# A change to a kernel

A Trainium2 kernel in raw Bass for eight cores. Each change is traced through the code before it is run; then its result is given, and at the end why.

## The inputs

From the reference program:

~~~python
D_MODEL = 1024
BATCH = 32
SEQ = 2048
DEPTH = 1
HEAD_DIM = 64
N_HEADS = D_MODEL // HEAD_DIM
NSA_HEADS = N_HEADS // 2
SB_HEADS = N_HEADS - NSA_HEADS
NSA_KV_GROUPS = 2
NSA_REP = NSA_HEADS // NSA_KV_GROUPS
CMP_BLOCK = 32
CMP_STRIDE = 16
CMP_HIDDEN = 256
SEL_BLOCK = 64
SEL_TOP = 8
SEL_QBLK = 32
WINDOW = 512
QBLK = 128
N_BUCKETS = 32
MAX_DISTANCE = 128
D_FF = 2816
CONV_WIDTH = 3
EPS = 1e-6
NEG_INF = -1e30
FORCED_BONUS = 1e6
NSA_WIDTH = NSA_HEADS * HEAD_DIM
SB_WIDTH = SB_HEADS * HEAD_DIM
KV_WIDTH = NSA_KV_GROUPS * HEAD_DIM
GATE_WIDTH = NSA_HEADS * 3
IN_SPLIT_SIZES = (NSA_WIDTH, KV_WIDTH, KV_WIDTH, KV_WIDTH, KV_WIDTH, KV_WIDTH, KV_WIDTH,
                  GATE_WIDTH, SB_WIDTH, SB_WIDTH, SB_WIDTH)
IN_COLS = sum(IN_SPLIT_SIZES)
def setup_inputs(seed: int = 0) -> dict:
    key = jax.random.key(seed)
    ks = jax.random.split(key, 24)
    f32 = jnp.float32
    L = DEPTH
    def normal(k, shape, scale):
        return jax.random.normal(k, shape, f32) * scale
    def gain(k, shape):
        return 1.0 + 0.02 * jax.random.normal(k, shape, f32)
    return {
        'x': normal(ks[0], (BATCH, SEQ, D_MODEL), 1.0),
        'norm1_w': gain(ks[1], (L, D_MODEL)),
        'w_in': normal(ks[2], (L, D_MODEL, IN_COLS), D_MODEL ** -0.5),
        'cmp_pos_k': normal(ks[3], (L, CMP_BLOCK, HEAD_DIM), 0.1),
        'cmp_pos_v': normal(ks[4], (L, CMP_BLOCK, HEAD_DIM), 0.1),
        'cmp_k_w1': normal(ks[5], (L, CMP_BLOCK * HEAD_DIM, CMP_HIDDEN), (CMP_BLOCK * HEAD_DIM) ** -0.5),
        'cmp_k_w2': normal(ks[6], (L, CMP_HIDDEN, HEAD_DIM), CMP_HIDDEN ** -0.5),
        'cmp_v_w1': normal(ks[7], (L, CMP_BLOCK * HEAD_DIM, CMP_HIDDEN), (CMP_BLOCK * HEAD_DIM) ** -0.5),
        'cmp_v_w2': normal(ks[8], (L, CMP_HIDDEN, HEAD_DIM), CMP_HIDDEN ** -0.5),
        'gate_b': normal(ks[9], (L, GATE_WIDTH), 0.01),
        'nsa_out_norm_w': gain(ks[10], (L, NSA_WIDTH)),
        'sb_out_norm_w': gain(ks[11], (L, SB_WIDTH)),
        'w_out': normal(ks[12], (L, D_MODEL, D_MODEL), D_MODEL ** -0.5),
        'norm2_w': gain(ks[13], (L, D_MODEL)),
        'w_up': normal(ks[14], (L, D_MODEL, 2 * D_FF), D_MODEL ** -0.5),
        'conv_w': normal(ks[15], (L, CONV_WIDTH, 2 * D_FF), CONV_WIDTH ** -0.5),
        'conv_b': normal(ks[16], (L, 2 * D_FF), 0.01),
        'w_down': normal(ks[17], (L, D_FF, D_MODEL), D_FF ** -0.5),
        'rel_bias': normal(ks[18], (N_BUCKETS, NSA_HEADS), 0.1),
        'final_norm_w': gain(ks[19], (D_MODEL,)),
    }
~~~

## The kernel

This version passes the check below. Parts that the changes do not touch are left out, as marked.

~~~python
import numpy as np
from contextlib import ExitStack
import concourse.bass as bass
import concourse.mybir as mybir
from concourse.bass_utils import run_bass_kernel_spmd
F32 = mybir.dt.float32
BF16 = mybir.dt.bfloat16
AF = mybir.ActivationFunctionType
ALU = mybir.AluOpType
AX = mybir.AxisListType
T = 2048
D = 1024
DFF = 2816
NCORE = 8
NEG = -30000.0
EPS = 1e-6
ENGS = ['pe', 'act', 'dve', 'pool', 'sp']
CH = 4096
NWS = 5
class Task:
    def __init__(self, eng, prio, grp, cost, r, w, ops):
        self.eng, self.prio, self.grp, self.cost, self.r, self.w, self.ops = eng, prio, grp, cost, r, w, ops
        self.nbytes = 0
def _hpush(h, x):
    h.append(x)
    i = len(h) - 1
    while i > 0:
        p = (i - 1) // 2
        if h[p] <= h[i]:
            break
        h[p], h[i] = h[i], h[p]
        i = p
# ... lines 33 to 130 left out
class Sched:
    def __init__(self):
        self.prog = {e: [] for e in ENGS}
        self.cnt = {e: 0 for e in ENGS}
        self.seen = {e: {} for e in ENGS}
        self.lastw = {}
        self.readers = {}
        self.dcnt = {}
        self.targets = {e: set() for e in ENGS}
        self.rec = None
        self.prio = 0.0
        self.grp = 0
    def _collect(self, r, w):
        deps = set()
        for k in r:
            deps.update(self.lastw.get(k, ()))
        for k in w:
            deps.update(self.lastw.get(k, ()))
            deps.update(self.readers.get(k, ()))
        return deps
# ... lines 151 to 165 left out
    def _record(self, opid, r, w):
        for k in r:
            self.readers.setdefault(k, set()).add(opid)
        for k in w:
            self.lastw[k] = {opid}
            self.readers[k] = set()
    def brk(self):
        self.grp += 1
    def fence(self, old, new):
        if self.rec is not None:
            self.rec.append(Task('fence', self.prio, self.grp, 0.0, set(), set(old) | set(new), [(tuple(old), tuple(new))]))
            return
        deps = self._collect((), list(old) + list(new))
        for k in new:
            self.lastw[k] = set(deps)
            self.readers[k] = set()
# ... lines 182 to 197 left out
    def dma(self, eng, out, in_, slot, r=(), w=(), nbytes=262144):
        if self.rec is not None:
            t = Task(eng, self.prio, self.grp, 0.55 if eng == 'pool' else 0.06, set(r), set(w), [(out, in_, slot, r, w)])
            t.nbytes = nbytes
            self.rec.append(t)
            self.brk()
            return
        waits = self._waits(eng, self._collect(r, w))
        n = self.dcnt.get(slot, 0) + 1
        self.dcnt[slot] = n
        src = ('dma', slot)
        self.prog[eng].append((waits, (lambda e, o=out, i=in_: e.dma_start(out=o, in_=i)), (src, n)))
        self._record((src, n), r, w)
    def flush(self):
# ... lines 212 to 236 left out
    def emit(self, nc, st):
        sems = {}
        def getsem(key):
            if key not in sems:
                sems[key] = st.enter_context(nc.semaphore("s%d" % len(sems)))
            return sems[key]
# ... lines 243 to 246 left out
        def wait_of(src, v):
            if isinstance(src, tuple):
                return getsem(src), 16 * v
            k = rank[src][v]
            return getsem((src, k // CH)), k % CH + 1
# ... lines 252 to 266 left out
        def run(name, e):
            for ws, fn, inc in plan[name]:
                for (s, v) in ws:
                    e.wait_ge(s, v)
                if fn is not None:
                    ins = fn(e)
                    if inc is not None:
                        ins.then_inc(inc[0], inc[1])
        block = st.enter_context(nc.Block())
        @block.tensor
        def _(e):
            run('pe', e)
        @block.scalar
        def _(e):
            run('act', e)
        @block.vector
        def _(e):
            run('dve', e)
        @block.gpsimd
        def _(e):
            run('pool', e)
        @block.sync
        def _(e):
            run('sp', e)
class Arena:
    def __init__(self, t, nelem_bf16):
        self.t = t
        self.n = nelem_bf16
        self.off = 0
        self.peak = 0
    def mark(self):
        return self.off
    def release(self, m):
        self.off = m
# ... lines 301 to 322 left out
def _t5_bucket_np(dist):
    n = np.maximum(dist, 0)
    nf = np.maximum(n, 1).astype(np.float32)
    lb = 16 + (np.log(nf / 16.0) / np.log(8.0) * 16.0).astype(np.int32)
    lb = np.minimum(lb, 31)
    return np.where(n < 16, n, lb)
def _win_chunks():
    ch = []
    for c in range(4):
        ch.append(list(range(128 * c, 128 * c + 128)))
    for g in range(2):
        ch.append(list(range(512 + 64 * g, 576 + 64 * g)) + list(range(640 + 64 * g, 704 + 64 * g)))
    ch.append(list(range(768, 896)))
    ch.append(list(range(1024, 1152)))
    for c in range(8):
        ch.append(list(range(1304 + 128 * c, 1304 + 128 * c + 128)))
    return ch
TA_COLS = list(range(896, 1024)) + list(range(1152, 1280)) + list(range(1280, 1304))
TB_COLS = list(range(2328, 2840))
# ... lines 342 to 406 left out
    cp = np.stack([cw[0], cw[1], cw[2], cb], axis=1).reshape(44, 128, 4).transpose(1, 0, 2)
# ... lines 408 to 410 left out
def build_program(nseq):
    nc = bass.Bass("TRN2", target_bir_lowering=False)
    S = Sched()
    dr = {}
    def din(name, shape):
        dr[name] = nc.dram_tensor(name, list(shape), F32, kind="ExternalInput").ap()
        return dr[name]
# ... lines 418 to 450 left out
    out_d = nc.dram_tensor("out", [nseq, T, D], F32, kind="ExternalOutput").ap()
    st = ExitStack()
    NEL = 106000
    arena_t = st.enter_context(nc.sbuf_tensor("arena", [128, NEL], BF16))
    A = Arena(arena_t, NEL)
    PSA = st.enter_context(nc.psum_tensor("ps", [128, 8, 512], F32))
    PS = [PSA[:, i, :] for i in range(8)]
    def psf(b):
        return PS[b]
    def psb(b):
        return PS[b].bitcast(BF16)
    def nel(ap):
        k = 1
        for q_ in ap.shape[1:]:
            k *= q_
        return k
    def mm(out, lhsT, rhs, start, stop, r, w, skip=False, half=False):
        c_ = max(0.07, 0.00043 * nel(out)) * (0.5 if half else 1.0)
        S.op('pe', lambda e, o=out, l=lhsT, rr=rhs, s0=start, s1=stop, sk=skip: e.matmul(o, lhsT=l, rhs=rr, start=s0, stop=s1, skip_group_check=sk), r=r, w=w, cost=c_)
    def tp(out, in_, idn, r, w):
        S.op('pe', lambda e, o=out, i=in_, d=idn: e.transpose(o, i, d), r=r, w=w, cost=0.12)
    def act(out, in_, func, r, w, bias=None, scale=None, accum=None, eng='act'):
        kw = {}
        if bias is not None:
            kw['bias'] = bias
        if scale is not None:
            kw['scale'] = scale
        if accum is not None:
            kw['accum_out'] = accum
        S.op('act', lambda e, o=out, i=in_, f=func, k=kw: e.activation(out=o, in_=i, func=f, **k), r=r, w=w, cost=0.18 + 0.00084 * nel(out) + (0.2 if accum is not None else 0.0))
    def vcost(eng, out, *ins):
        per = 0.0021 if eng == 'pool' else (0.00053 if all(q_.dtype == BF16 for q_ in (out,) + ins) else 0.00106)
        return 0.16 + per * nel(out)
    def tt(eng, out, in0, in1, op, r, w):
        S.op(eng, lambda e, o=out, a=in0, b=in1, p=op: e.tensor_tensor(out=o, in0=a, in1=b, op=p), r=r, w=w, cost=vcost(eng, out, in0, in1))
    def ts(eng, out, in0, s1, s2, op0, op1, r, w):
        if s2 is None:
            S.op(eng, lambda e, o=out, a=in0, s=s1, p=op0: e.tensor_single_scalar(out=o, in_=a, scalar=s, op=p), r=r, w=w, cost=vcost(eng, out, in0))
        else:
            S.op(eng, lambda e, o=out, a=in0, x1=s1, x2=s2, p0=op0, p1=op1: e.tensor_scalar(out=o, in0=a, scalar1=x1, scalar2=x2, op0=p0, op1=p1), r=r, w=w, cost=vcost(eng, out, in0))
    def stt(eng, out, in0, scalar, in1, op0, op1, r, w):
        S.op(eng, lambda e, o=out, a=in0, s=scalar, b=in1, p0=op0, p1=op1: e.scalar_tensor_tensor(out=o, in0=a, scalar=s, in1=b, op0=p0, op1=p1), r=r, w=w, cost=vcost(eng, out, in0))
    def cp(eng, out, in_, r, w):
        if eng == 'act':
            S.op('act', lambda e, o=out, i=in_: e.copy(out=o, in_=i), r=r, w=w, cost=0.18 + 0.00084 * nel(out))
        else:
            S.op(eng, lambda e, o=out, i=in_: e.tensor_copy(out=o, in_=i), r=r, w=w, cost=vcost(eng, out, in_))
    def rsq(vec, scale, key):
        act(vec, vec, AF.Ln, [key], [key], bias=EPS, scale=scale)
        act(vec, vec, AF.Exp, [key], [key], scale=-0.5)
    def run_pipeline(items, lags):
        n = len(items)
        L = max(lags)
        for s_ in range(n + L):
            for j_, lag in enumerate(lags):
                k = s_ - lag
                if 0 <= k < n:
                    items[k][j_]()
    def run_sched(items):
        ev = {}
        for k, stages in enumerate(items):
            for (lag, prio, fn) in stages:
                ev.setdefault(k + lag, []).append((prio, k, len(ev), fn))
        for s_ in sorted(ev):
            for e_ in sorted(ev[s_], key=lambda q: q[:2]):
                e_[3]()
    def memset(eng, ap, val, w):
        S.op(eng, lambda e, a=ap, v=val: e.memset(a, v), r=(), w=w, cost=0.1 + 0.0005 * nel(ap))
    def recip(v, key):
        S.op('dve', lambda e, v=v: e.reciprocal(out=v, in_=v), r=[key], w=[key], cost=0.17 + 0.0011 * nel(v))
    def reduce_add(out, in_, r, w):
        S.op('dve', lambda e, o=out, i=in_: e.tensor_reduce(out=o, in_=i, axis=AX.X, op=ALU.add), r=r, w=w, cost=0.16 + 0.00106 * nel(in_))
    ident = A.alloc([128], BF16)
# ... lines 524 to 527 left out
    strict = A.alloc([128], BF16)
    wincorr = A.alloc([128], BF16)
    band = A.alloc([224], BF16)
    patc = A.alloc([8, 512], BF16)
    addc = A.alloc([16, 32], F32)
    corr = A.alloc([8, 256], BF16)
    vcA = A.alloc([2, 97], BF16)
    b31c = A.alloc([8], F32)
# ... lines 536 to 538 left out
    onormw = A.alloc([512], F32)
    w2k = A.alloc([2, 128], BF16)
    w2v = A.alloc([2, 64], BF16)
    cbrow = A.alloc([256], F32)
# ... lines 543 to 545 left out
    S.rec = []
    S.prio = 1.0
    def ld(eng, dst, src, slot, wkey):
        S.dma(eng, dst, src, slot=slot, r=ld_after, w=wkey if isinstance(wkey, list) else [wkey], nbytes=512 * nel(dst))
    ld_after = []
    vck = [('vc', Q) for Q in range(4)]
    S.prio = -2.0
    ld('pool', ident, cid_d, 'c0', 'ident')
    ld('sp', normw1, n1_d[0:1, :].partition_broadcast(128), 'c10', 'normw1')
    S.prio = 1.0
# ... lines 556 to 558 left out
    def init_late():
        ld_after.append(('ub0', 1))
        S.prio = 1.0
        init_consts()
        S.prio = 0.0
    m0 = A.mark()
    corg = A.alloc([8, 256], F32)
    patg = A.alloc([8, 512], F32)
    cmk = A.alloc([256], F32)
    pmk = A.alloc([512], F32)
    posT = A.alloc([32], BF16)
    posB = A.alloc([32, 64], BF16)
    m0e = A.mark()
    A.release(m0)
    def init_consts():
        ld('sp', b31c, b31_d[0:1, :].partition_broadcast(128), 'c17', 'b31c')
        ld('pool', wincorr, cwc_d, 'c3', 'wincorr')
        ld('pool', band[0:42], cbd_d, 'c4', 'band')
        ld('sp', addc.rearrange("p a b -> p (a b)"), cadd_d, 'c5', 'addc')
        ld('pool', vcA[:, 0, 65:97], covl_d, 'c6', vck)
        ld('pool', vcA[:, 1, 65:97], covl_d, 'c7', vck)
        ld('sp', onormw, on_d[0:1, 0:512].partition_broadcast(128), 'c13', 'onormw')
        ld('pool', w2k.rearrange("p a b -> p (a b)"), w2k_d.rearrange("p a b -> p (a b)"), 'c14', 'w2k')
        ld('pool', w2v.rearrange("p a b -> p (a b)"), w2v_d.rearrange("p a b -> p (a b)"), 'c15', 'w2v')
        ld('pool', posT, posT_d, 'c16', 'posT')
        ld('sp', corg.rearrange("p a b -> p (a b)"), cor_d.rearrange("p a b -> p (a b)"), 'c18', 'corg')
        ld('sp', cmk, ccm_d, 'c23', 'cmk')
        ld('sp', patg[0:42].rearrange("p a b -> p (a b)"), pat_d.rearrange("p a b -> p (a b)"), 'c19', 'patg')
        ld('sp', pmk[0:42], cpm_d, 'c24', 'pmk')
        for h in range(8):
            stt('dve', corr[:, h, :], corg[:, h, :], b31c[:, h:h + 1], cmk, ALU.subtract, ALU.add, ['corg', 'b31c', 'cmk'], ['corr'])
        for h in range(8):
            stt('dve', patc[0:42, h, :], patg[0:42, h, :], b31c[0:42, h:h + 1], pmk[0:42], ALU.subtract, ALU.add, ['patg', 'b31c', 'pmk'], ['patc'])
        cp('dve', posB, posT.unsqueeze(2).to_broadcast([128, 32, 64]), ['posT'], ['posB'])
        S.prio = 2.0
        ld('pool', tri, ctri_d, 'c1', 'tri')
        ld('pool', trix, ctrx_d, 'c20', 'trix')
        ld('pool', strict, cstr_d, 'c2', 'strict')
        ld('sp', ones2, cone_d, 'c21', 'ones2')
        ld('sp', onormT, onT_d, 'c22', 'onormT')
        ld('sp', convp.rearrange("p a b -> p (a b)"), cp_d.rearrange("p a b -> p (a b)"), 'c9', 'convp')
    S.prio = -1.0
# ... lines 601 to 606 left out
    def w_load(src):
        k = wstate['issued']
        S.dma('pool', ws[k % NWS], src, slot='ws%d' % (k % NWS), w=[('ws', k % NWS)], nbytes=262144)
        wstate['issued'] = k + 1
    def w_issue():
        k = wstate['mlp']
        if k < len(mlp_plan):
            wstate['mlp'] = k + 1
            w_load(mlp_plan[k])
    def w_get():
        k = wstate['next']
        wstate['next'] = k + 1
        assert k < wstate['issued']
        return ws[k % NWS].rearrange("p (a b) -> p a b", a=8), ('ws', k % NWS)
    lo64, hi64 = slice(0, 64), slice(64, 128)
    groups = {}
    def buf(group, shape, dtype, keys):
        o0 = A.off
        ap = A.alloc(shape, dtype)
        groups.setdefault(group, []).append((o0, A.off, list(keys)))
        return ap
    live = [(m0, m0e, ['corg', 'patg', 'cmk', 'pmk', 'posT', 'posB'])]
    def claim(group):
        for (o0, o1, keys) in groups[group]:
# ... lines 631 to 647 left out
    qa = buf('att1', [8, 512], BF16, ['qa', ('qm', 0), ('qm', 1)])
    ksA = buf('att1', [2, 2048], BF16, ['ksM'] + [('ks', Q) for Q in R4])
    kwA = buf('att1', [2, 2, 512], BF16, [('kw', 0), ('kw', 1)])
    kcvcT = buf('att1', [16, 33, 2], BF16, ['kcvc', 'kch'])
    kcmpT = buf('att1', [2, 128], BF16, [('kc', Q) for Q in R4])
# ... lines 653 to 657 left out
    PT = [buf('n', [2, 512], BF16, [('PT', k)]) for k in range(4)]
# ... lines 659 to 682 left out
    geluT = buf('c', [2, 128], BF16, ['geluT'])
# ... lines 684 to 733 left out
    def fbank(ring):
        pos['f'] += 1
        return ring[pos['f'] % len(ring)]
    def evac(eng, dst, src, scale, rk, wk):
        if eng == 'act':
            act(dst, src, AF.Copy, rk, wk, scale=scale)
        else:
            ts('dve', dst, src, scale, None, ALU.mult, None, rk, wk)
    def chain(bk, n, l_fn, r_fn, rk):
        for dc in range(8):
            if dc == 4:
                S.brk()
                S.prio += 1.0
            mm(psf(bk)[:, 0:n], l_fn(dc), r_fn(dc), dc == 0, dc == 7, rk, [('ps', bk)])
        S.brk()
    def proj_F(Q, ch, ring, engs, parts):
        def go():
            w_load(win_d[ch].rearrange("p a b -> p (a b)"))
            wch, wk = w_get()
            bk = fbank(ring)
            chain(bk, 512, lambda dc: wch[:, dc, :], lambda dc: uT[:, dc, :], [wk, 'uT'])
            eng = engs[pos['f'] % len(engs)]
            for (dst, src, scale, keyw) in parts:
                evac(eng, dst, src(psf(bk)), scale, [('ps', bk)], [keyw])
        return go
    def norm1_units(b, Q, ring):
        units = []
        for il in range(4):
            def mk(il=il):
                i = 4 * Q + il
                xb, kx = xb4[il % 2], ('xb4', il % 2)
                ub, ku = ub3[il % 2], ('ub', il % 2)
                if Q == 0:
                    xb, kx = xb0[il % 3], ('xb0', il % 3)
                    ub, ku = ub0[il % 2], ('ub0', il % 2)
                kr = ('rstd', i)
                rc = rstd[:, i:i + 1]
                def go():
                    S.dma('sp', xb, x_d[b, 128 * i:128 * i + 128, :], slot='y%d' % (il % 3 if Q == 0 else 4 + il % 2), w=[kx], nbytes=524288)
                    if Q <= 1:
                        act(ub, xb, AF.Square, [kx], [ku, kr], accum=rc)
                    else:
                        tt('dve', xsq, xb, xb, ALU.mult, [kx], ['xsq'])
                        reduce_add(rc, xsq, ['xsq'], [kr])
                    rsq(rc, 1.0 / D, kr)
                    stt('dve', ub, xb, rc, normw1, ALU.mult, ALU.mult, [kx, kr, 'normw1'], [ku])
                    bk = fbank(ring)
                    S.brk()
                    for dc in range(8):
                        tp(psb(bk)[:, dc * 128:(dc + 1) * 128], ub[:, dc * 128:(dc + 1) * 128], ident, [ku, 'ident'], [('ps', bk)])
                    S.brk()
                    cp('dve', uT[:, :, 128 * il:128 * il + 128], psb(bk).rearrange("p (a b) -> p a b", a=8), [('ps', bk)], ['uT'])
                return go
            units.append(mk())
        return units
    def projn_units(Q, ring, engs):
        units = []
        for c in range(4):
            units.append(proj_F(Q, c, ring, engs, [(qa[0:64, 2 * c + e, :], (lambda p, e=e: p[64 * e:64 * e + 64, :]), 0.125, 'qa') for e in range(2)]))
        for g in range(2):
            units.append(proj_F(Q, 4 + g, ring, engs, [(kcvcT[:, :, 1:33, g].rearrange("p j n -> p n j"), (lambda p: p.rearrange("p (n j) -> p n j", j=16)), 1.0, 'kcvc')]))
        units.append(proj_F(Q, 6, ring, engs, [(ksA[0:64, g, 512 * Q:512 * Q + 512], (lambda p, g=g: p[64 * g:64 * g + 64, :]), 1.0, ('ks', Q)) for g in range(2)]))
        units.append(proj_F(Q, 7, ring, engs, [(kwA[0:64, g, Q % 2, :], (lambda p, g=g: p[64 * g:64 * g + 64, :]), 1.0, ('kw', Q % 2)) for g in range(2)]))
        for il in range(4):
            def mk(il=il):
                i = 4 * Q + il
                def go():
                    bk = fbank(ring)
                    chain(bk, 280, lambda dc: uT[:, dc, 128 * il:128 * il + 128], lambda dc: wta[:, dc, :], ['wta', 'uT'])
                    cp('dve', vAll[:, i, :, :, 0:64], psf(bk)[:, 0:256].rearrange("p (v g d) -> p v g d", v=2, g=2), [('ps', bk)], [('va', Q)])
                    tt('dve', gT[:, i, :], psf(bk)[:, 256:280], gateb, ALU.add, [('ps', bk), 'gateb'], [('gT', Q)])
                    if il == 3:
                        gv = gT[:, 4 * Q:4 * Q + 4, :]
                        act(gv, gv, AF.Exp, [('gT', Q)], [('gT', Q)], scale=-1.0)
                        ts('dve', gv, gv, 1.0, None, ALU.add, None, [('gT', Q)], [('gT', Q)])
                        recip(gv, ('gT', Q))
                return go
            units.append(mk())
        return units
    def comp_units(Q, ring):
        w1_, w1k = (w1s0, 'w1s0') if Q == 0 else (w1sb, 'w1sb')
        def c0():
            S.dma('pool', w1_.rearrange("p a b -> p (a b)"), w1_d.rearrange("p a b -> p (a b)"), slot=w1k, w=[w1k], nbytes=2097152)
        def c1():
            bk = fbank(ring)
            for i in range(32):
# ... lines 820 to 822 left out
                for kv in range(2):
                    rows = slice(64 * kv, 64 * kv + 64)
                    mm(psf(bk)[rows, 0:256], kcvcT[rows, i % 16, i // 16:i // 16 + 32, :].rearrange("p n g -> p (n g)"), w1_[rows, i, :], i == 0, i == 31, [w1k, 'kcvc', 'kch'], [('ps', bk)], skip=True, half=True)
            S.brk()
            if Q < 3:
                cp('dve', kcvcT[:, :, 0, :], kcvcT[:, :, 32, :], ['kcvc'], ['kch'])
            tt('dve', gx, psf(bk)[:, 0:256], cbrow, ALU.add, [('ps', bk), 'cbrow'], ['gx'])
            tt('dve', gt_, gx, gx, ALU.mult, ['gx'], ['gt'])
# ... lines 831 to 833 left out
            ts('dve', gt_, gt_, 1.0, None, ALU.add, None, ['gt'], ['gt'])
            recip(gt_, 'gt')
            tt('dve', gel, gx, gt_, ALU.mult, ['gx', 'gt'], ['gel'])
        def c2():
            bk = fbank(ring)
            for hcc in range(2):
                tp(psb(bk)[:, 128 * hcc:128 * hcc + 128], gel[:, 128 * hcc:128 * hcc + 128], ident, ['gel', 'ident'], [('ps', bk)])
            S.brk()
            cp('dve', geluT.rearrange("p a b -> p (a b)"), psb(bk)[:, 0:256], [('ps', bk)], ['geluT'])
        def c3():
            bk = fbank(ring)
            for hcc in range(2):
                mm(psf(bk)[0:64, 0:64], w2k[:, hcc, 0:64], geluT[:, hcc, 0:64], hcc == 0, hcc == 1, ['w2k', 'geluT'], [('ps', bk)], skip=True)
            S.brk()
            cp('dve', kcmpT[0:64, :, 32 * Q:32 * Q + 32], psf(bk)[0:64, 0:64].rearrange("p (n g) -> p g n", g=2), [('ps', bk)], [('kc', Q)])
            if Q == 0:
                memset('dve', kcmpT[0:64, :, 0:1], 0.0, [('kc', 0)])
        def c4():
            bk = fbank(ring)
            for g in range(2):
                for hcc in range(2):
                    mm(psf(bk)[0:32, 64 * g:64 * g + 64], geluT[:, hcc, 64 + g:128:2], w2v[:, hcc, :], hcc == 0 and g == 0, hcc == 1, ['w2v', 'geluT'], [('ps', bk)], skip=True)
            S.brk()
            cp('dve', vcA[32 * Q:32 * Q + 32, :, 0:64], psf(bk)[0:32, 0:128].rearrange("p (g d) -> p g d", g=2), [('ps', bk)], [('vc', Q)])
            if Q == 0:
                memset('dve', vcA[0:1, :, 0:64], 0.0, [('vc', 0)])
        return [c0, c1, c2, c3, c4]
    def projs_units(Q, ring, engs):
        def w0():
            S.dma('pool', wtb.rearrange("p a b -> p (a b)"), wtb_d.rearrange("p a b -> p (a b)"), slot='wtb', w=['wtb'], nbytes=1048576)
        units = [w0]
        for il in range(4):
            def mk(il=il):
                i = 4 * Q + il
                def go():
                    bk = fbank(ring)
                    chain(bk, 512, lambda dc: uT[:, dc, 128 * il:128 * il + 128], lambda dc: wtb[:, dc, :], ['wtb', 'uT'])
                    cp(engs[pos['f'] % len(engs)], vS[:, i, :], psf(bk), [('ps', bk)], [('vs', Q)])
                return go
            units.append(mk())
        return units
    def projqk_units(Q, hps, ring, engs):
        units = []
        for c in hps:
            units.append(proj_F(Q, 8 + c, ring, engs, [(qsT[:, c, :], (lambda p: p), 0.125, ('qs', c))]))
            units.append(proj_F(Q, 12 + c, ring, engs, [(ksbT[:, c, 512 * Q:512 * Q + 512], (lambda p: p), 1.0, ('kb', Q, c))]))
        return units
    st_ = {'f': 0}
    def zslot():
        pos['z'] += 1
        return 2 * (pos['z'] % 2)
    OB = 4
    okeys = [('ps', 4), ('ps', 5)]
    def finalize(g, rp, branch, Q):
        on, kon = onsa2[g], ('onsa', g)
# ... lines 889 to 891 left out
        OO = PSA[:, OB:OB + 2, :].rearrange("p e (a c) -> p e a c", a=4)
        h0 = 4 * g + 2 * rp
        ts('dve', rd, OO[:, :, :, 64], 1e-30, None, ALU.max, None, okeys, [('rd', f)])
        recip(rd, ('rd', f))
        gv = gT.rearrange("p a (h b) -> p b h a", b=3)[:, branch, h0:h0 + 2, 4 * Q:4 * Q + 4]
        tt('dve', sc, rd, gv, ALU.mult, [('rd', f), ('gT', Q)], [('sc', f)])
        ov = on.rearrange("p (a r) d -> p r a d", a=4)[:, 2 * rp:2 * rp + 2, :, :]
        scb = sc.unsqueeze(3).to_broadcast([128, 2, 4, 64])
        if branch == 0:
            tt('dve', impS[g][:, 2 * rp:2 * rp + 2, :, :], OO[:, :, :, 65:97], rd.unsqueeze(3).to_broadcast([128, 2, 4, 32]), ALU.mult, okeys + [('rd', f)], [('imp', g)])
        if branch == 2:
            tt('dve', ov, OO[:, :, :, 0:64], scb, ALU.mult, okeys + [('sc', f)], [kon])
        else:
            tt('dve', tm, OO[:, :, :, 0:64], scb, ALU.mult, okeys + [('sc', f)], [('tm', f)])
            tt('dve', ov, ov, tm, ALU.add, [('tm', f), kon], [kon])
    def topk(g, Q, ring):
# ... lines 908 to 910 left out
        for tl in range(4):
            S.op('dve', lambda e, tl=tl, sc_=sc_: e.max(out=top8[:, tl, :], in_=sc_[:, tl, :]), r=[ksc], w=['top8'], cost=0.2)
        ts('dve', thr, top8[:, :, 7], -5e29, None, ALU.max, None, ['top8'], ['thr'])
        tt('dve', negm[g], sc_, thr.unsqueeze(2).to_broadcast([128, 4, 32]), ALU.is_lt, [ksc, 'thr'], [('negm', g)])
        bk = fbank(ring)
        S.brk()
        for tl in range(4):
            tp(psb(bk)[0:32, tl * 128:tl * 128 + 128], negm[g][:, tl, :], ident, [('negm', g), 'ident'], [('ps', bk)])
        S.brk()
        cp('dve', qa[64:96, 4 * g:4 * g + 4, :], psb(bk)[0:32, 0:512].unsqueeze(1).to_broadcast([32, 4, 512]), [('ps', bk)], [('qm', g)])
    def headnorm(g, Q, ring):
        on, kon = onsa2[g], ('onsa', g)
# ... lines 923 to 926 left out
        tt('dve', nmb[g], sqt.rearrange("p (a r) d -> p a (r d)", a=4),
           onormw[:, 256 * g:256 * g + 256].unsqueeze(1).to_broadcast([128, 4, 256]), ALU.mult, ['sqt', 'onormw'], [('nm', g)])
        bk = fbank(ring)
        S.brk()
        for cc in range(2):
            for tl in range(4):
                tp(psb(bk)[:, 512 * cc + 128 * tl:512 * cc + 128 * tl + 128], nmb[g][:, tl, 128 * cc:128 * cc + 128], ident, [('nm', g), 'ident'], [('ps', bk)])
        S.brk()
        cp('act', mixT[:, 2 * g:2 * g + 2, 512 * Q:512 * Q + 512], psb(bk).rearrange("p (a b) -> p a b", a=2), [('ps', bk)], [('mix', Q)])
    def at(p0, lag):
        S.brk()
        S.prio = p0 + lag
    def cmp_item(Q, g, rp, k_, ring):
        def go(p0):
            zb = zslot()
            zk = [('ps', zb), ('ps', zb + 1)]
            pt, pk = PT[k_ % 4], ('PT', k_ % 4)
            nv = 32 * Q + 32
            hh = [4 * g + 2 * rp, 4 * g + 2 * rp + 1]
            kck = [('kc', q_) for q_ in range(Q + 1)]
            at(p0, 0)
            for e in range(2):
                mm(psf(zb + e)[0:nv, :], kcmpT[0:64, g, 0:nv], qa[0:64, hh[e], :], True, False, kck + ['qa'], [zk[e]])
            for e in range(2):
                mm(psf(zb + e)[0:nv, :], band[0:42, 96 - 32 * Q:96 - 32 * Q + nv], patc[0:42, hh[e], :], False, True, ['band', 'patc'], [zk[e]])
            act(pt[0:nv], PSA[0:nv, zb:zb + 2, :], AF.Exp, zk, [pk])
            at(p0, 2)
            for e in range(2):
                O = psf(OB + e).rearrange("p (a c) -> p a c", a=4)
                for tl in range(4):
                    mm(O[:, tl, 0:97], pt[0:nv, e, 128 * tl:128 * tl + 128], vcA[0:nv, g, :], tl == 0, tl == 3, [pk] + [('vc', q_) for q_ in range(Q + 1)], [okeys[e]], skip=True)
            at(p0, 2)
            finalize(g, rp, 0, Q)
            if rp == 1:
                at(p0, 4)
                topk(g, Q, ring)
        return go
    def att_item(Q, g, rp, branch, segs, first, last, k_, ring):
        def go(p0):
            zb = zslot()
            zk = [('ps', zb), ('ps', zb + 1)]
            pt, pk = PT[k_ % 4], ('PT', k_ % 4)
            hh = [4 * g + 2 * rp, 4 * g + 2 * rp + 1]
            lo = 128 * min(sg[1] for sg in segs)
            hi = 128 * (max(sg[2] for sg in segs) + 1)
            at(p0, 0)
            for e in range(2):
                ops = []
                for (c, t0, t1) in segs:
                    if branch == 1:
                        kT, kk = ksA[0:96, g, 128 * c:128 * c + 128], [('ks', c // 4), 'ksM']
                    else:
                        kT, kk = kwA[0:96, g, c // 4 % 2, 128 * (c % 4):128 * (c % 4) + 128], [('kw', c // 4 % 2)]
                    ops.append((kT, qa[0:96, hh[e], 128 * t0:128 * t1 + 128], 128 * t0, 128 * t1 + 128, kk + ['qa', ('qm', g)]))
                for (c, t0, t1) in segs:
                    a0, a1 = max(t0, c - 4 * Q), min(t1, c + 1 - 4 * Q)
                    if a0 <= a1:
                        o0 = a0 + 4 * Q - c
                        ops.append((ident, corr[:, hh[e], 128 * o0:128 * o0 + 128 * (a1 - a0 + 1)], 128 * a0, 128 * a1 + 128, ['ident', 'corr']))
                    if branch == 2 and t0 <= c + 4 - 4 * Q <= t1:
                        tw = c + 4 - 4 * Q
                        ops.append((ident, wincorr, 128 * tw, 128 * tw + 128, ['ident', 'wincorr']))
                for n_, (l_, r_, c0, c1, kk) in enumerate(ops):
                    mm(psf(zb + e)[:, c0:c1], l_, r_, n_ == 0, n_ == len(ops) - 1, kk, [zk[e]], skip=True)
            act(pt[:, :, lo:hi], PSA[:, zb:zb + 2, lo:hi], AF.Exp, zk, [pk])
            at(p0, 2)
            st0 = first
            for e in range(2):
                O = psf(OB + e).rearrange("p (a c) -> p a c", a=4)
                st1 = st0
                for (c, t0, t1) in segs:
                    for tl in range(t0, t1 + 1):
                        mm(O[:, tl, 0:65], pt[:, e, 128 * tl:128 * tl + 128], vAll[:, c, 0 if branch == 1 else 1, g, :], st1, False, [pk, ('va', c // 4)], [okeys[e]], skip=True)
                        st1 = False
            if last:
                at(p0, 2)
                finalize(g, rp, branch, Q)
                if branch == 1 and rp == 1:
                    at(p0, 6)
                    headnorm(g, Q, ring)
        return go
    def win_segs(Q):
        if Q == 0:
            return [[(0, 0, 3)], [(1, 1, 3)], [(2, 2, 3)], [(3, 3, 3)]]
        return [[(4 * Q - 4, 0, 0), (4 * Q + 1, 1, 3)], [(4 * Q - 3, 0, 1), (4 * Q + 2, 2, 3)], [(4 * Q - 2, 0, 2), (4 * Q + 3, 3, 3)],
                [(4 * Q - 1, 0, 3)], [(4 * Q, 0, 3)]]
    def nsa_items(Q, ring):
        items = []
        for branch, gs in ((2, (0,)), (0, (0,)), (2, (1,)), (0, (1,)), (1, (0, 1))):
            for g in gs:
                for rp in range(2):
                    if branch == 0:
                        items.append(cmp_item(Q, g, rp, len(items), ring))
                        continue
                    sl = win_segs(Q) if branch == 2 else [[(c, max(0, c - 4 * Q), 3)] for c in range(4 * Q + 4)]
                    for n_, segs in enumerate(sl):
                        items.append(att_item(Q, g, rp, branch, segs, n_ == 0, n_ == len(sl) - 1, len(items), ring))
        return items
    def sb_item(Q, hp, c, k_, ring):
        def go(p0):
            lo = 128 * (max(c, 4 * Q) - 4 * Q)
            zb = 0
            E, SP, X = Eb[k_ % 3], SPb[k_ % 3], Xb[k_ % 3]
            kE, kS, kX = ('E', k_ % 3), ('SP', k_ % 3), ('X', k_ % 3)
            diag = c >= 4 * Q
            first = (c == 4 * Q + 3)
            zk = [('ps', zb), ('ps', zb + 1)]
            ck = [('ps', 4), ('ps', 5)]
            hs = [lo64, hi64]
            at(p0, 0)
            for e in range(2):
                mm(psf(zb + e)[:, lo:512], ksbT[hs[e], hp, 128 * c:128 * c + 128], qsT[hs[e], hp, lo:512], True, not diag, [('kb', c // 4, hp), ('qs', hp)], [zk[e]], half=True)
            if diag:
                for e in range(2):
                    mm(psf(zb + e)[:, lo:lo + 128], ident, strict, False, True, ['ident', 'strict'], [zk[e]])
            act(E[:, :, lo:512], PSA[:, zb:zb + 2, lo:512], AF.Exp, zk, [kE])
            act(SP[:, :, lo:512], E[:, :, lo:512], AF.Ln, [kE], [kS], bias=1.0)
            at(p0, 1)
            for e in range(2):
                mm(psf(4 + e)[:, lo:512], tri, SP[:, e, lo:512], first, c == 0, ['tri', kS], [ck[e]], skip=True)
            act(X[:, :, lo:512], PSA[:, 4:6, lo:512], AF.Exp, ck, [kX], scale=-1.0)
            tt('dve', X[:, :, lo:512], E[:, :, lo:512], X[:, :, lo:512], ALU.mult, [kE, kX], [kX])
            at(p0, 1.5)
            if c > 0:
                for e in range(2):
                    mm(psf(4 + e)[:, lo:512], trix, SP[:, e, lo:512], False, False, ['trix', kS], [ck[e]], skip=True)
            at(p0, 2)
            for e in range(2):
                mm(psf(6)[hs[e], lo:512], vS[:, c, 128 * hp + 64 * e:128 * hp + 64 * e + 64], X[:, e, lo:512], first, c == 0, [kX, ('vs', c // 4)], [('ps', 6)], skip=True, half=True)
            if c == 0:
                ob, ko = osb[hp % 2], ('osb', hp % 2)
                cp('dve', ob, psf(6), [('ps', 6)], [ko])
                tt('dve', rsd, ob, ob, ALU.mult, [ko], ['rsd'])
                at(p0, 4)
                nb = fbank(ring)
                mm(psf(nb), ones2, rsd, True, True, ['ones2', 'rsd'], [('ps', nb)])
                at(p0, 4)
                act(rsd, psf(nb), AF.Ln, [('ps', nb), 'rsd'], ['rsd'], bias=EPS, scale=1.0 / 64)
                act(rsd, rsd, AF.Exp, ['rsd'], ['rsd'], scale=-0.5)
                stt('dve', mixT[:, 4 + hp, 512 * Q:512 * Q + 512], ob, onormT[:, 4 + hp:5 + hp], rsd, ALU.mult, ALU.mult, [ko, 'onormT', 'rsd'], [('mix', Q)])
        return go
    def sb_items(Q, ring):
        items = []
        for hp in range(4):
            for c in range(4 * Q + 3, -1, -1):
                items.append(sb_item(Q, hp, c, len(items), ring))
        return items
# ... lines 1074 to 1076 left out
        for (units, f0, f1) in fills:
# ... lines 1078 to 1092 left out
    def out_units(b, i, ring, busy):
# ... lines 1094 to 1096 left out
        rc, kr = rstd[:, i:i + 1], ('rstd', i)
        def u_h(half):
            def go():
                if half == 0:
                    S.dma('sp', xb, x_d[b, 128 * i:128 * i + 128, :], slot='hx%d' % (i % 2), w=[kx], nbytes=524288)
                bk = fbank(ring)
                for c in range(8):
                    if c == 4:
                        S.brk()
                        S.prio += 1.0
                    mm(psf(bk), mixT[:, c, 128 * i:128 * i + 128], wout[:, c, 512 * half:512 * half + 512], c == 0, c == 7, [('mix', i // 4), 'wout'], [('ps', bk)])
                S.brk()
                sl = slice(512 * half, 512 * half + 512)
                tt('dve', h_[:, sl], psf(bk), xb[:, sl], ALU.add, [('ps', bk), kx], [kh])
            return go
        def u_n():
            S.dma('sp', out_d[b, 128 * i:128 * i + 128, :], h_, slot='hst%d' % (i % 3), r=[kh], w=[('outh', i)], nbytes=524288)
            if busy:
                tt('pool', xb, h_, h_, ALU.mult, [kh], [kx])
                reduce_add(rc, xb, [kx], [kr])
            else:
                act(ub, h_, AF.Square, [kh], [ku, kr], accum=rc)
            rsq(rc, 1.0 / D, kr)
            stt('dve', ub, h_, rc, normw2, ALU.mult, ALU.mult, [kh, kr, 'normw2'], [ku])
        def u_t():
            bk = fbank(ring)
            S.brk()
            for dc in range(8):
                tp(psb(bk)[:, dc * 128:(dc + 1) * 128], ub[:, dc * 128:(dc + 1) * 128], ident, [ku, 'ident'], [('ps', bk)])
            S.brk()
            cp('dve' if busy or i % 2 else 'act', u2T[:, :, 128 * i:128 * i + 128], psb(bk).rearrange("p (a b) -> p a b", a=8), [('ps', bk)], [('u2', i)])
        return [u_h(0), u_h(1), u_n, u_t]
    def out_seq(b, tiles, ring, busy):
        us = [out_units(b, i, ring, busy) for i in tiles]
        seq = []
        for k in range(len(us) + 1):
            if k < len(us):
                seq += us[k][:3]
            if k > 0:
                seq.append(us[k - 1][3])
        return seq
    def actT(j):
        return actL[:, j, :] if j < 16 else actH[:, j - 16, :]
    def up_items(b, blk):
        items = []
        for j in range(22):
            def go(p0, j=j):
                n_ = j % 2
                for which, accs, fc in ((0, accg, j), (1, accv_, 22 + j)):
                    wch, wk = w_get()
                    pb = 4 * n_ + 2 * which
                    gk = [('ps', pb), ('ps', pb + 1)]
                    for half in range(2):
                        at(p0, 0)
                        c0 = 1024 * blk + 512 * half
                        for dc in range(8):
                            mm(psf(pb + half), wch[:, dc, :], u2T[:, dc, c0:c0 + 512], dc == 0, dc == 7, [wk] + [('u2', i) for i in range(c0 // 128, c0 // 128 + 4)], [gk[half]])
                    G = PSA[:, pb:pb + 2, :].rearrange("p a b -> p (a b)")
                    ac, ak = accs[n_], ('acc', which, n_)
                    act(ac, G, AF.Identity, gk + ['convp'], [ak], bias=convp[:, fc, 3:4], scale=convp[:, fc, 2:3])
                    stt('dve', ac[:, 1:1024], G[:, 0:1023], convp[:, fc, 1:2], ac[:, 1:1024], ALU.mult, ALU.add, gk + ['convp', ak], [ak])
                    stt('dve', ac[:, 2:1024], G[:, 0:1022], convp[:, fc, 0:1], ac[:, 2:1024], ALU.mult, ALU.add, gk + ['convp', ak], [ak])
                    if blk == 0:
                        cp('dve', halo[:, fc, :], G[:, 1022:1024], gk + [ak], [('halo', fc)])
                    else:
                        stt('dve', ac[:, 0:2], halo[:, fc, :], convp[:, fc, 0:1], ac[:, 0:2], ALU.mult, ALU.add, [('halo', fc), 'convp', ak], [ak])
                        stt('dve', ac[:, 0:1], halo[:, fc, 1:2], convp[:, fc, 1:2], ac[:, 0:1], ALU.mult, ALU.add, [('halo', fc), 'convp', ak], [ak])
                    w_issue()
                act(accg[n_], accg[n_], AF.Silu, [('acc', 0, n_)], [('acc', 0, n_)])
                tt('pool', actT(j), accg[n_], accv_[n_], ALU.mult, [('acc', 0, n_), ('acc', 1, n_)], [('act', j)])
                if blk == 0:
                    S.dma('pool', wdn[:, j, :], wdn_d[j], slot='wdn%d' % (j % 4), r=[('act', max(0, j - 2))], w=[('wdn', j)], nbytes=262144)
            items.append(go)
        return items
    def down_items(b, blk):
        items = []
        for tl in range(8):
            i = 8 * blk + tl
            for half in range(2):
                def go(p0, tl=tl, i=i, half=half):
                    xb, kx = dxb[i % 2], ('dx', i % 2)
                    ob, ko = dob[i % 2], ('do', i % 2)
                    kf = ('fx', i)
                    if half == 0:
                        S.dma('sp', xb, out_d[b, 128 * i:128 * i + 128, :], slot='dx%d' % (i % 2), r=[('outh', i)], w=[kx], nbytes=524288)
                    pb = 4 + (2 * tl + half) % 4
                    at(p0, 0)
                    for j in range(22):
                        if j in (8, 16, 20):
                            S.brk()
                        mm(psf(pb), actT(j)[:, 128 * tl:128 * tl + 128], wdn[:, j, 512 * half:512 * half + 512], j == 0, j == 21, [('act', j), ('wdn', j)], [('ps', pb)])
                    S.brk()
                    sl = slice(512 * half, 512 * half + 512)
                    tt('dve', xb[:, sl], psf(pb), xb[:, sl], ALU.add, [('ps', pb), kx], [kx])
                    if half == 1:
                        act(ob, xb, AF.Square, [kx], [ko, kf], accum=fx[:, i:i + 1])
                        rsq(fx[:, i:i + 1], 1.0 / D, kf)
                        stt('dve', ob, xb, fx[:, i:i + 1], normwf, ALU.mult, ALU.mult, [kx, kf, 'normwf'], [ko])
                        S.dma('sp', out_d[b, 128 * i:128 * i + 128, :], ob, slot='ost%d' % (i % 2), r=[ko], w=[('outf', i), ('outh', i)], nbytes=524288)
                items.append(go)
        return items
    def prelude(b, ring):
        def p0():
            claim('att1')
            claim('x0')
            S.dma('pool', wta.rearrange("p a b -> p (a b)"), wta_d.rearrange("p a b -> p (a b)"), slot='wta', w=['wta'], nbytes=573440)
            for g in range(2):
                S.dma('pool', ksA[64:96, g, :], cblk_d, slot='blk%d' % g, w=['ksM'])
            memset('dve', kwA[64:96].rearrange("p a b c -> p (a b c)").bitcast(F32), 0.0, [('kw', 0), ('kw', 1)])
            memset('dve', qa[64:96].rearrange("p a b -> p (a b)").bitcast(F32), 0.0, [('qm', 0), ('qm', 1)])
            memset('dve', vAll[:, :, :, :, 64:65], 1.0, [('va', Q) for Q in range(4)])
            memset('dve', kcvcT[:, :, 0:1, :], 0.0, ['kch'])
        def p1():
            claim('w10')
            comp_units(0, ring)[0]()
        def p2():
            bk = fbank(ring)
            for i in range(32):
                for kv in range(2):
                    rows = slice(64 * kv, 64 * kv + 64)
                    mm(psf(bk)[rows, 0:256], posB[rows, i, :], w1s0[rows, i, :], i == 0, i == 31, ['w1s0', 'posB'], [('ps', bk)], skip=True, half=True)
            S.brk()
            cp('dve', cbrow, psf(bk)[:, 0:256], [('ps', bk)], ['cbrow'])
        return [p0] + norm1_units(b, 0, ring) + ([init_late] if b == 0 else []) + [p1] + projn_units(0, ring, ['act', 'dve']) + ([p2] if b == 0 else [])
    RP = [0, 1, 2, 3]
# ... lines 1222 to 1225 left out
    for b in range(nseq):
        S.prio = pos['p'] + 0.5
# ... lines 1228 to 1234 left out
        for Q in range(4):
            claim('n')
            claim('wtb')
            RN, RS = [6, 7], [2, 3, 7]
# ... lines 1239 to 1243 left out
            claim('s')
            units = projqk_units(Q, range(nh, 4), RS, ['dve'])
            if Q < 3:
                cu = comp_units(Q + 1, RS)
                def c_1(cu=cu):
                    claim('c')
                    cu[1]()
                units += [cu[0]] + norm1_units(b, Q + 1, RS) + projn_units(Q + 1, RS, ['act', 'dve'] if Q == 0 else ['dve']) + [c_1] + cu[2:]
            else:
                def o_0():
                    claim('u2')
                    claim('out')
                    S.dma('pool', wout, wout_d.rearrange("c p n -> p c n"), slot='wout', w=['wout'], nbytes=2097152)
                    S.dma('sp', normw2, n2_d[0:1, :].partition_broadcast(128), slot='nw2', w=['normw2'], nbytes=524288)
# ... lines 1258 to 1281 left out
_CACHE = {}
def kernel(**inputs):
    x = np.ascontiguousarray(np.asarray(inputs['x'], dtype=np.float32))
    B = x.shape[0]
# ... lines 1286 to 1299 left out
~~~

## The check

Each version is built for the chip and then run in the instruction-level simulator with its race detector on. The run must end, and the outputs must be finite and agree with the reference within bounds. A version can fail by a data race, a semaphore race, a deadlock, NaN or inf, wrong values, a read of memory that it has not written, or a refusal by the build. The simulator fills memory that was never written with NaN and refuses most reads of bytes that still belong to an earlier tile. The race detector takes semaphore waits and drains, with what follows from them, as order. Queue order serves between TensorE's matmuls and transposes, except in the row-tile case below; on another engine it does not order a compute instruction's write after an earlier compute instruction's read, whatever the distance. It also counts as data races, when nothing orders them, two engines on one PSUM bank and 32-partition quadrant, reads included; two matmuls from different row tiles of one tiling mode into one bank and quadrant; and two Pool instructions in which different Q7 cores both read or both write the same 16 partitions, the cores being counted from each operand's start partition. A wait on an engine's compute instruction covers its earlier compute instructions. Most reads of SBUF or PSUM bytes last written under another tensor's name are refused, padding included.

## Change 1, to the kernel above

~~~diff
--- before.py
+++ after.py
@@ -573,6 +573,9 @@
     def init_consts():
         ld('sp', b31c, b31_d[0:1, :].partition_broadcast(128), 'c17', 'b31c')
         ld('pool', wincorr, cwc_d, 'c3', 'wincorr')
+        memset('dve', band.bitcast(F32), 0.0, ['band'])
+        memset('dve', patc[0:64].rearrange("p a b -> p (a b)").bitcast(F32), 0.0, ['patc'])
+        memset('dve', patc[64:128, 4:8, :].rearrange("p a b -> p (a b)").bitcast(F32), 0.0, ['q2'])
         ld('pool', band[0:42], cbd_d, 'c4', 'band')
         ld('sp', addc.rearrange("p a b -> p (a b)"), cadd_d, 'c5', 'addc')
         ld('pool', vcA[:, 0, 65:97], covl_d, 'c6', vck)
@@ -789,11 +792,11 @@
     def projn_units(Q, ring, engs):
         units = []
         for c in range(4):
-            units.append(proj_F(Q, c, ring, engs, [(qa[0:64, 2 * c + e, :], (lambda p, e=e: p[64 * e:64 * e + 64, :]), 0.125, 'qa') for e in range(2)]))
+            units.append(proj_F(Q, c, ring, engs, [(qa[0:64, 2 * c + e, :], (lambda p, e=e: p[64 * e:64 * e + 64, :]), 0.125, 'qa') for e in range(2)] + [(patc[64:128, c, :], (lambda p: p[64:128, :]), 0.125, 'q2')]))
         for g in range(2):
             units.append(proj_F(Q, 4 + g, ring, engs, [(kcvcT[:, :, 1:33, g].rearrange("p j n -> p n j"), (lambda p: p.rearrange("p (n j) -> p n j", j=16)), 1.0, 'kcvc')]))
         units.append(proj_F(Q, 6, ring, engs, [(ksA[0:64, g, 512 * Q:512 * Q + 512], (lambda p, g=g: p[64 * g:64 * g + 64, :]), 1.0, ('ks', Q)) for g in range(2)]))
-        units.append(proj_F(Q, 7, ring, engs, [(kwA[0:64, g, Q % 2, :], (lambda p, g=g: p[64 * g:64 * g + 64, :]), 1.0, ('kw', Q % 2)) for g in range(2)]))
+        units.append(proj_F(Q, 7, ring, engs, [(kwA[64 * e:64 * e + 64, g, Q % 2, :], (lambda p, g=g: p[64 * g:64 * g + 64, :]), 1.0, ('kw', Q % 2)) for e in range(2) for g in range(2)]))
         for il in range(4):
             def mk(il=il):
                 i = 4 * Q + il
@@ -843,11 +846,11 @@
         def c3():
             bk = fbank(ring)
             for hcc in range(2):
-                mm(psf(bk)[0:64, 0:64], w2k[:, hcc, 0:64], geluT[:, hcc, 0:64], hcc == 0, hcc == 1, ['w2k', 'geluT'], [('ps', bk)], skip=True)
+                mm(psf(bk)[:, 0:64], w2k[:, hcc, :], geluT[:, hcc, 0:64], hcc == 0, hcc == 1, ['w2k', 'geluT'], [('ps', bk)], skip=True)
             S.brk()
-            cp('dve', kcmpT[0:64, :, 32 * Q:32 * Q + 32], psf(bk)[0:64, 0:64].rearrange("p (n g) -> p g n", g=2), [('ps', bk)], [('kc', Q)])
+            cp('dve', kcmpT[:, :, 32 * Q:32 * Q + 32], psf(bk)[:, 0:64].rearrange("p (n g) -> p g n", g=2), [('ps', bk)], [('kc', Q)])
             if Q == 0:
-                memset('dve', kcmpT[0:64, :, 0:1], 0.0, [('kc', 0)])
+                memset('dve', kcmpT[:, :, 0:1], 0.0, [('kc', 0)])
         def c4():
             bk = fbank(ring)
             for g in range(2):
@@ -936,6 +939,9 @@
     def at(p0, lag):
         S.brk()
         S.prio = p0 + lag
+    qk = ['qa', 'q2']
+    def qe(e, h, c0, c1):
+        return qa[0:64, h, c0:c1] if e == 0 else patc[64:128, h // 2, c0:c1]
     def cmp_item(Q, g, rp, k_, ring):
         def go(p0):
             zb = zslot()
@@ -946,9 +952,9 @@
             kck = [('kc', q_) for q_ in range(Q + 1)]
             at(p0, 0)
             for e in range(2):
-                mm(psf(zb + e)[0:nv, :], kcmpT[0:64, g, 0:nv], qa[0:64, hh[e], :], True, False, kck + ['qa'], [zk[e]])
+                mm(psf(zb + e)[0:nv, :], kcmpT[64 * e:64 * e + 64, g, 0:nv], qe(e, hh[0], 0, 512), True, False, kck + [qk[e]], [zk[e]], half=True)
             for e in range(2):
-                mm(psf(zb + e)[0:nv, :], band[0:42, 96 - 32 * Q:96 - 32 * Q + nv], patc[0:42, hh[e], :], False, True, ['band', 'patc'], [zk[e]])
+                mm(psf(zb + e)[0:nv, :], band[:, 96 - 32 * Q:96 - 32 * Q + nv], patc[:, hh[e], :], False, True, ['band', 'patc', 'q2'], [zk[e]])
             act(pt[0:nv], PSA[0:nv, zb:zb + 2, :], AF.Exp, zk, [pk])
             at(p0, 2)
             for e in range(2):
@@ -970,24 +976,25 @@
             lo = 128 * min(sg[1] for sg in segs)
             hi = 128 * (max(sg[2] for sg in segs) + 1)
             at(p0, 0)
+            ops = []
+            for (c, t0, t1) in segs:
+                for e in range(2):
+                    if branch == 1:
+                        ops.append((e, ksA[0:96, g, 128 * c:128 * c + 128], qa[0:96, hh[e], 128 * t0:128 * t1 + 128], 128 * t0, 128 * t1 + 128, [('ks', c // 4), 'ksM', 'qa', ('qm', g)], False))
+                    else:
+                        ops.append((e, kwA[64 * e:64 * e + 64, g, c // 4 % 2, 128 * (c % 4):128 * (c % 4) + 128], qe(e, hh[0], 128 * t0, 128 * t1 + 128), 128 * t0, 128 * t1 + 128, [('kw', c // 4 % 2), qk[e]], True))
             for e in range(2):
-                ops = []
-                for (c, t0, t1) in segs:
-                    if branch == 1:
-                        kT, kk = ksA[0:96, g, 128 * c:128 * c + 128], [('ks', c // 4), 'ksM']
-                    else:
-                        kT, kk = kwA[0:96, g, c // 4 % 2, 128 * (c % 4):128 * (c % 4) + 128], [('kw', c // 4 % 2)]
-                    ops.append((kT, qa[0:96, hh[e], 128 * t0:128 * t1 + 128], 128 * t0, 128 * t1 + 128, kk + ['qa', ('qm', g)]))
                 for (c, t0, t1) in segs:
                     a0, a1 = max(t0, c - 4 * Q), min(t1, c + 1 - 4 * Q)
                     if a0 <= a1:
                         o0 = a0 + 4 * Q - c
-                        ops.append((ident, corr[:, hh[e], 128 * o0:128 * o0 + 128 * (a1 - a0 + 1)], 128 * a0, 128 * a1 + 128, ['ident', 'corr']))
+                        ops.append((e, ident, corr[:, hh[e], 128 * o0:128 * o0 + 128 * (a1 - a0 + 1)], 128 * a0, 128 * a1 + 128, ['ident', 'corr'], False))
                     if branch == 2 and t0 <= c + 4 - 4 * Q <= t1:
                         tw = c + 4 - 4 * Q
-                        ops.append((ident, wincorr, 128 * tw, 128 * tw + 128, ['ident', 'wincorr']))
-                for n_, (l_, r_, c0, c1, kk) in enumerate(ops):
-                    mm(psf(zb + e)[:, c0:c1], l_, r_, n_ == 0, n_ == len(ops) - 1, kk, [zk[e]], skip=True)
+                        ops.append((e, ident, wincorr, 128 * tw, 128 * tw + 128, ['ident', 'wincorr'], False))
+            of = [[n_ for n_, o_ in enumerate(ops) if o_[0] == e] for e in range(2)]
+            for n_, (e, l_, r_, c0, c1, kk, hf) in enumerate(ops):
+                mm(psf(zb + e)[:, c0:c1], l_, r_, n_ == of[e][0], n_ == of[e][-1], kk, [zk[e]], skip=True, half=hf)
             act(pt[:, :, lo:hi], PSA[:, zb:zb + 2, lo:hi], AF.Exp, zk, [pk])
             at(p0, 2)
             st0 = first
@@ -1202,7 +1209,6 @@
             S.dma('pool', wta.rearrange("p a b -> p (a b)"), wta_d.rearrange("p a b -> p (a b)"), slot='wta', w=['wta'], nbytes=573440)
             for g in range(2):
                 S.dma('pool', ksA[64:96, g, :], cblk_d, slot='blk%d' % g, w=['ksM'])
-            memset('dve', kwA[64:96].rearrange("p a b c -> p (a b c)").bitcast(F32), 0.0, [('kw', 0), ('kw', 1)])
             memset('dve', qa[64:96].rearrange("p a b -> p (a b)").bitcast(F32), 0.0, [('qm', 0), ('qm', 1)])
             memset('dve', vAll[:, :, :, :, 64:65], 1.0, [('va', Q) for Q in range(4)])
             memset('dve', kcvcT[:, :, 0:1, :], 0.0, ['kch'])
~~~

### Trace

1. The diff, hunk by hunk.
- init_consts: three DVE memsets, on `band` (all 128 partitions), `patc[0:64]`, and `patc[64:128, 4:8, :]` under a new key 'q2'.
- projn_units: chunks 0..3 get a third evacuation to `patc[64:128, c, :]`; chunk 7 writes `kwA` on both partition halves, four evacuations instead of two.
- c3: the matmul goes from 64 to 128 output rows using all of `w2k`; `kcmpT` is copied and zeroed on 128 partitions.
- New `qk`, `qe`.
- cmp_item: K=64 matmuls on row halves by `e`; the band matmul is K=128 instead of 42.
- att_item: `ops` is built over both `e`; the window branch uses K=64 row halves.
- prelude: the zeroing of `kwA[64:96]` is removed.

2. Do the memsets cover what the widened reads need, and do they clobber anything? The band matmul reads `patc[:, hh[e], :]` with hh in 0..7 on 128 partitions. Rows 0:42 come from the `stt` under 'patc'; rows 42:64 from the memset of `patc[0:64]`. Rows 64:128 of columns 4..7 come from the 'q2' memset, and of columns 0..3 from the evacuation. Every byte has a writer. `band` rows 42:128 are zero and rows 0:42 are loaded later under 'band', a WAW on one key, which `_collect` orders. Zero weights times finite q values contribute 0, so the extra rows add nothing.

3. Can the zeroing land after the real data? init_late stands before `projn_units(0, ...)` in prelude's list, so the memsets are recorded first. Memset and `stt` share 'patc'; the column 4..7 memset and the evacuations share 'q2' and touch disjoint bytes. `band.bitcast(F32)` turns 224 elements into 112 words, and the two patc pieces are contiguous per partition (4096 and 2048 elements), so the views are whole words. Offsets come from alloc, which is left out; the allocated sizes shown are even.

4. Is q in the right head slot? For chunk c, `p[64e:64e+64]` is head 2c+e. The new part stores `p[64:128]`, head 2c+1, in `patc[64:128, c]`. In cmp_item g=0, rp=0: hh=[0,1], `qe(1, 0, ...)` reads `patc[64:128, 0]`, head 1. Middle case g=0, rp=1: hh[0]=2, column 1, head 3. Last g=1, rp=1: hh[0]=6, column 3, head 7. Each is hh[1], scaled by 0.125 like qa.

5. Is there a WAR hazard on q2 when projn_units(Q+1) overwrites it? The score matmuls list `qk[e]`, and the band matmul lists 'q2' for every head, even for columns 0..3 read only against zeros. The next evacuation has w=['q2'], and `_collect` adds readers. For a second sequence the same key holds and `patc` is not an arena group that gets reclaimed. The evacuation on ACT or DVE therefore waits for the PE readers.

6. `kwA` without its memset. At Q=0 the list `for e in range(2) for g in range(2)` writes (e,g) = (0,0), (0,1), (1,0), (1,1) at slot 0, 512 columns each, under ('kw',0). Window reads use rows 64e..64e+63 only, so no row outside a written half is read. Q=0 reads c=0..3, slot 0. Q=1 reads c=0..7: c=0..3 slot 0, c=4..7 slot 1, written by Q=1's projection. Q=3 reads c=8..15, slots 0 and 1. Moving PSUM partitions 0:64 to SBUF 64:128 is a shift with aligned starts. The 'att1' group still carries both kw keys.

7. Dropping the mask rows from the window product: earlier those rows had zero in kwA, so the sum was over 64 rows. K=64 gives the same value. Branch 1 still uses 96 rows of ksA and qa, with all eight qa heads still written.

8. c3: `w2k[:, hcc, :]` is 128 columns, output `psf(bk)[:, 0:64]`, two matmuls with start on the first. kcmpT rows 64:128 hold the compressed key only if columns 64:128 of w2k repeat columns 0:64. `w2k_d` fills the whole [2,128] buffer, so nothing is unwritten; the host lines that build its content are left out, and the values remain unsettled. w2v is only 64 wide while w2k was allocated 128, which fits a doubled copy. The zeroing of block 0 covers both halves at Q=0.

9. Row tiles: can two row tiles of one mode hit one bank? For e=0, rows 0-63 go to bank zb; for e=1, rows 64-127 go to zb+1, zb in {0,2}. They may run concurrently, as the Trainium skill's tensor engine page states, but in separate banks. The second write to each bank is the question. In cmp_item a K=42 band matmul would take the lower row tile into bank zb+1, beside the upper tile; now it is K=128, full-row mode, so it is not another tile of the same mode. In att_item the second writes use `ident`, also 128 rows. Window segments for one e stay in one row half.

10. Earlier occupants of the banks: the prelude uses ring banks [0,1,2,3], fills use rings such as [2,3,7] or [6,7], and comp c1 puts upper rows into quadrants 2,3 of its bank. Every such bank is read by DVE or ACT under its ('ps', bank) key before the next writer, so a semaphore path separates it from the next item's row tiles. zb banks are read by the Exp before reuse.

11. Accumulation flags, Q=1 window first item: segs (0,0,0),(5,1,3). ops run e=0,1,0,1, then the corrections. `of[0][0]`=0 and `of[1][0]`=1, so each bank's start is its first write. Per the Trainium skill's PSUM page the start clears the bits of the whole 2 KiB bank, so columns 128:512 overwrite on first touch and corrections add. Q=0 item (3,3,3): one score per e plus the correction; the flag indices are again correct. Q=2 cmp: nv=96, both matmuls write the same 96 partitions.

12. Start partitions: kcmpT[64:128] pairs with patc[64:128], kwA[64:128] likewise, so row positions agree at 64. Each changed PSUM evacuation has a single tensor input. Added tasks change costs and add key dependences; list_schedule is left out, and no new cyclic key dependence appears in the printed lines.

13. Weighing: no fault was followed to a failure. The riskiest new access is the full-height read of `patc` with q2 inside it, closed by the 'q2' key and the memset of columns 4..7; bank sharing by row tiles closes through the 128-row band matmul. The open point is the unseen upper half of w2k, which would give wrong values if not a copy. The forecast is a pass.

Verdict before the run: it passes the check (chance of passing: 82 in 100).

### Result

The version passed the check. It also gave the right result on a Trainium2 chip.

## Why change 1 passed

A near version failed with a data race:

~~~text
PsumBankConflict: PSUM bank conflict (core 0): PE WRITE(ps) and the earlier PE WRITE(ps) both use PSUM bank 3, partitions 0-31, and nothing orders them: the earlier instruction is PE instruction #352 and engine PE is only synchronized with PE instructions through #328. PSUM collision: two Tensor Engine matmuls from different row tiles (stationary operands at SBUF partitions 64 and 0, tiling mode 64x32) write the same PSUM bank quadrant (partitions 0-31 and 0-31) without ordering. The PE array runs different row tiles of one tiling mode concurrently; on trn2 this is NRT error 1004 (PSUM_COLLISION) at 4 or more fp32 columns per matmul and silently wrong sums at 1-2 columns.
[cut]
~~~

From that version to this one:

~~~diff
--- before.py
+++ after.py
@@ -574,4 +574,7 @@
         ld('sp', b31c, b31_d[0:1, :].partition_broadcast(128), 'c17', 'b31c')
         ld('pool', wincorr, cwc_d, 'c3', 'wincorr')
+        memset('dve', band.bitcast(F32), 0.0, ['band'])
+        memset('dve', patc[0:64].rearrange("p a b -> p (a b)").bitcast(F32), 0.0, ['patc'])
+        memset('dve', patc[64:128, 4:8, :].rearrange("p a b -> p (a b)").bitcast(F32), 0.0, ['q2'])
         ld('pool', band[0:42], cbd_d, 'c4', 'band')
         ld('sp', addc.rearrange("p a b -> p (a b)"), cadd_d, 'c5', 'addc')
@@ -952,5 +955,5 @@
                 mm(psf(zb + e)[0:nv, :], kcmpT[64 * e:64 * e + 64, g, 0:nv], qe(e, hh[0], 0, 512), True, False, kck + [qk[e]], [zk[e]], half=True)
             for e in range(2):
-                mm(psf(zb + e)[0:nv, :], band[0:42, 96 - 32 * Q:96 - 32 * Q + nv], patc[0:42, hh[e], :], False, True, ['band', 'patc'], [zk[e]])
+                mm(psf(zb + e)[0:nv, :], band[:, 96 - 32 * Q:96 - 32 * Q + nv], patc[:, hh[e], :], False, True, ['band', 'patc', 'q2'], [zk[e]])
             act(pt[0:nv], PSA[0:nv, zb:zb + 2, :], AF.Exp, zk, [pk])
             at(p0, 2)
~~~

The place most likely to break is the band matmul in `cmp_item`. The e=1 score now uses `kcmpT[64 * e:64 * e + 64, g, 0:nv]`, a stationary operand at partition 64, and writes bank zb+1. The band matmul then accumulates into that bank.

In the near version it read `band[0:42, ...]`, a stationary operand at partition 0. The message names both parts: start partitions 64 and 0, mode 64x32, bank 3, partitions 0-31. With zb=2 and e=1, zb+1 is 3, and Q=0 gives nv=32. The message does not print the source lines, but the code and the diff fix them: among the printed matmuls with at most 32 output rows, only the `cmp_item` scores and band matmuls have contractions of 64 rows or fewer, and the band matmul is the only TensorE line that differs between the two versions.

The deciding rule is in the message and on the Trainium skill's PSUM page: different row tiles of one tiling mode must not write one bank and quadrant without ordering. Queue order does not serve there.

The line that prevents it is `band[:, 96 - 32 * Q:96 - 32 * Q + nv], patc[:, hh[e], :]`: with 128 contraction rows it is no second 64-row tile.

The three memsets make the wide read sound. `band` rows 42:128 are zero, `patc` rows 42:64 are zero, and the upper half of `patc` is zeroed or holds finite q. The extra products add nothing. The kernel before the change used partition 0 for both matmuls.

The trace in hindsight. The forecast was right. Step 9 decided it: "a K=42 band matmul would take the lower row tile into bank zb+1, beside the upper tile" is the very pair that the near version's message points to, and the 128-row operand closes it. Step 2 closed the other half by covering every byte of the wider read. Step 8 rested on left-out host lines for the upper columns of `w2k`; the passing values settle that columns 64:128 serve as the second copy of the key weights. Step 12 left the list scheduler open, and the completed run settles that for the simulated program; the chip run also ended with the right result.

To carry over. When a matmul is moved to a stationary operand at partition 64, check every other matmul that accumulates into the same bank and quadrant: one with a short contraction starting at partition 0 can be a different row tile of the same mode, while one over all 128 rows is not. If the contraction is widened for this, check that the added rows are written and multiply to zero.
